# A change to a kernel

A Trainium2 kernel in raw Bass. Each change is traced through the code before it is run; then its result is given, and at the end why.

## The inputs

From the reference program:

~~~python
D_MODEL = 2048
BATCH = 1
SEQ = 256
DEPTH = 1
D_MIX = D_MODEL
MLSTM_WIDTH = D_MIX // 2
MLSTM_HEADS = 4
MLSTM_HEAD_DIM = MLSTM_WIDTH // MLSTM_HEADS
MLSTM_CHUNK = 128
CONV_WIDTH = 4
S5_WIDTH = D_MIX - MLSTM_WIDTH
S5_GROUP = 16
S5_GROUPS = S5_WIDTH // S5_GROUP
S5_STATE = 64
S5_DT_MIN = 1e-3
S5_DT_MAX = 1e-1
PEER_HEADS = 8
PEER_NKEYS = 128
PEER_EXPERTS = PEER_NKEYS * PEER_NKEYS
PEER_TOPK = 16
PEER_QDIM = 256
PEER_BLOCK = 128
RMS_EPS = 1e-6
N_IN = 4 * MLSTM_WIDTH + 2 * MLSTM_HEADS + S5_WIDTH
HEAD_DIM = 128
SB_HEADS = 6
SB_BLOCK = 128
DIL_GROUPS = ((128, 1), (512, 4), (2048, 16))
DIL_HEADS_PER_GROUP = 2
DIL_HEADS = DIL_HEADS_PER_GROUP * len(DIL_GROUPS)
GLA_HEADS = 4
GLA_DK = 128
GLA_DV = 256
GLA_GATE_RANK = 16
GLA_GATE_TAU = 16.0
GLA_CHUNK = 64
N_BRANCH = 3
D_FF = -(-8 * D_MODEL // (3 * 256)) * 256
N_MOD = 6
EPS = 1e-6
SB_W = SB_HEADS * HEAD_DIM
DIL_W = DIL_HEADS * HEAD_DIM
DIL_OUT_W = DIL_HEADS_PER_GROUP * HEAD_DIM
def setup_inputs(seed=0):
    out = dict(first_inputs(seed))
    for name, value in second_inputs(seed + 1).items():
        if name != "x":
            out[name + "_2"] = value
    return out
def setup_inputs(seed=0):
    import zlib
    import numpy as np
    out = dict(_drawn_inputs(seed))
    spreads = {}
    factors = {'s5_lambda_re': 47.088,
     'norm1_gain_2': 8.0,
     'norm2_gain_2': 8.0,
     'sb_q_gain_2': 34.215,
     'sb_k_gain_2': 30.419,
     'dil_q_gain_2': 8.0,
     'dil_k_gain_2': 8.0,
     'b_gla_a_2': 8.0,
     'gla_out_gain_2': 8.0}
    for name, (base, spread) in spreads.items():
        noise = np.random.default_rng([zlib.crc32(name.encode()), seed]).standard_normal(out[name].shape)
        drawn = base * np.exp(spread * noise) if base else spread * noise
        out[name] = __import__('jax').numpy.asarray(drawn.astype(out[name].dtype))
    for name, factor in factors.items():
        out[name] = (out[name] * factor).astype(out[name].dtype)
    return out
~~~

## The kernel

This version passes the check below. Parts that the changes do not touch are left out, as marked.

~~~python
import math
from contextlib import ExitStack
import numpy as np
import concourse.bass as bass
from concourse import mybir
from concourse.alu_op_type import AluOpType as ALU
F32 = mybir.dt.float32
F32R = mybir.dt.float32r
U32 = mybir.dt.uint32
ACT = mybir.ActivationFunctionType
AX = mybir.AxisListType.X
P = 128
NB = 512
KS = 4
SLOTS = 4
PARTS = 2
# ... lines 17 to 20 left out
def build(nc, a, out):
    T, D = a["x"].shape[1:]
    TT = T // P
    KD = D // P
    EPS = 1e-6
    W = a["mlstm_norm_g"].shape[1]
    H = a["b_gates"].shape[1] // 2
    DH = W // H
# ... lines 29 to 53 left out
    FF = a["w_ffn_out_2"].shape[1]
    NMOD = 6
    assert TT == 2 and HD == P and TC * SC == TILES and PS * 2 == P
    ctx = ExitStack()
    with ctx:
        def sb(name, shape, dt=F32):
            return ctx.enter_context(nc.sbuf_tensor(name, shape, dt))
        phase_sems = []
        def sem(name):
            phase_sems.append(nc.alloc_semaphore(name=name))
            return phase_sems[-1]
# ... lines 65 to 68 left out
        ps = [ctx.enter_context(nc.psum_tensor(f"bank{i}", [P, NB], F32)) for i in range(8)]
# ... lines 70 to 74 left out
        def place_at(name, words, dt=F32, at=None):
            if at is None:
                at = taken_at[0]
                taken_at[0] += words
            assert at + words <= ARENA, (name, at + words - ARENA)
            return nc.alloc_sbuf_tensor_at(name, [P, words], dt, offset=base + 4 * at), at
        SLAB = KS * NB
        ring_, ring_at = place_at("ring", SLOTS * SLAB)
        ring_low_, _ = place_at("ring_low", SLOTS * SLAB, F32R, ring_at)
        high_, parts_at = place_at("slab_high", PARTS * SLAB, F32R)
        low_, low_at = place_at("slab_low", PARTS * SLAB, F32R)
        parts_, _ = place_at("parts_scratch", 2 * PARTS * SLAB, F32, parts_at)
        spare, _ = place_at("slab_low_scratch", PARTS * SLAB, F32, low_at)
        res_, _ = place_at("res", TT * D)
        aTh_, aT_at = place_at("left_high", KD * T, F32R)
        aTl_, _ = place_at("left_low", KD * T, F32R)
        aTs, _ = place_at("left_scratch", 2 * KD * T, F32, aT_at)
        ident, _ = place_at("ident", P)
        ones, _ = place_at("ones", P)
        upto, _ = place_at("upto", P)
        causal, _ = place_at("causal", P)
        small, _ = place_at("small", 256)
        POOL = ARENA - taken_at[0] - TT * D
        pool, pool_at = place_at("pool", POOL)
        nat_, _ = place_at("nat", TT * D)
        def view(ap, shape):
            names = "abcd"[:len(shape)]
            return ap.rearrange(f"p ({' '.join(names)}) -> p {' '.join(names)}", **dict(zip(names, shape)))
# ... lines 103 to 106 left out
        res, nat = view(res_[:, :], [TT, D]), view(nat_[:, :], [TT, D])
        aTh, aTl = view(aTh_[:, :], [KD, T]), view(aTl_[:, :], [KD, T])
# ... lines 109 to 112 left out
            def take(self, *shape):
                n = int(np.prod(shape))
                ap = self.tensor[:, self.at:self.at + n]
                self.at += n
                assert self.at <= self.tensor.shape[1], self.at
                return view(ap, shape) if len(shape) > 1 else ap
        landed = [ctx.enter_context(nc.semaphore(f"slab_landed{i}")) for i in range(SLOTS)]
        slabs_used = ctx.enter_context(nc.semaphore("slabs_used"))
        high_done = ctx.enter_context(nc.semaphore("slab_high_parts"))
        low_done = ctx.enter_context(nc.semaphore("slab_low_parts"))
# ... lines 123 to 133 left out
        OB = D // NB
# ... lines 135 to 174 left out
        (FRONT, W_OUT, ADA_N, PEER_Q, ADA_R, MIX, GATES, BRANCH, W_OUT2, FFN_IN, FFN_OUT) = range(11)
        SECTIONS = [
            Section(len(front), 1, front_slab),
            Section(OB, 4, plain(a["w_out"][0])),
            Section(ROWS_NORM2, 4, plain(w_ada, FIRST_NORM2 * NB)),
            Section(PH * 2 * HALF // NB, 4, plain(a["peer_wq"][0])),
            Section(ROWS_ROUTE, 4, plain(w_ada, (ROWS - ROWS_ROUTE) * NB)),
# ... lines 182 to 188 left out
        first_slab = [0]
# ... lines 190 to 201 left out
        def split_index(g):
            return g - whole_before[g]
# ... lines 204 to 245 left out
        def slab(pe, g, outs, lhs, k0, start, stop):
            pe.wait_ge(low_done, split_index(g) + 1)
            last = slab_products(split_index(g) % PARTS, outs, lhs, k0, start, stop)
            last.then_inc(slabs_used, 1)
# ... lines 250 to 257 left out
        def slab_products(part, outs, lhs, k0, start, stop, ks=range(KS)):
# ... lines 259 to 268 left out
        def high_part(act, g, i=None):
# ... lines 270 to 276 left out
        def low_part(eng, g, i=None):
            n, up = split_index(g), 0 if i is None else i * 8
            eng.wait_ge(high_done, up + (n + 1))
            dst = ring_low[:, g % SLOTS] if is_in_place(g) else low[:, n % PARTS]
            eng.tensor_tensor(dst, ring[:, g % SLOTS], high[:, n % PARTS].bitcast(F32), ALU.subtract)\
               .then_inc(low_done, 1)
# ... lines 283 to 317 left out
        def modulate(pe, g, row, bank, first=True, final=True):
# ... lines 319 to 327 left out
        def high_left(n, b):
            return nc.scalar.copy(aTh[:, 2 * n:2 * n + 2, :].rearrange("p k t -> p (k t)"), ps[b][:, :])
        def low_left(n, b):
            c = slice(2 * n, 2 * n + 2)
            return nc.vector.tensor_tensor(aTl[:, c, :].rearrange("p k t -> p (k t)"), ps[b][:, :],
                                           aTh[:, c, :].rearrange("p k t -> p (k t)").bitcast(F32), ALU.subtract)
# ... lines 334 to 348 left out
                def then(ins):
                    ins.then_inc(s_const, 1)
                    n[0] += 1
                    g.wait_ge(s_const, n[0])
# ... lines 353 to 382 left out
            def _(act):
                act.wait_ge(s_sz, 1)
                act.wait_ge(s_cl, 16)
                nc.scalar.activation(spread[:, :, 31], stat[:, 0:KD], ACT.Silu).then_inc(s_cs, 1)
                act.wait_ge(s_cs, 1)
        def norm_phase(name, gain, scale=None, shift=None, dst=None, transposed=True, split=True, modulation=None, more=None):
# ... lines 389 to 393 left out
            s_hi, s_lo, s_mod = sem(name + "_high"), sem(name + "_low"), sem(name + "_modulation")
# ... lines 395 to 423 left out
                    def then(ins):
                        ins.then_inc(s_step, 1)
                        c[0] += 1
                        dve.wait_ge(s_step, c[0])
# ... lines 428 to 474 left out
        place = Places(pool)
# ... lines 476 to 562 left out
            def _(sp):
                later_loads(sp)
                stream_on(sp, U0, U0 + 8)
                sp.wait_ge(s_late, 64)
# ... lines 567 to 655 left out
                def then(ins):
                    ins.then_inc(s_lin, 1)
                    c[0] += 1
                    dve.wait_ge(s_lin, c[0])
# ... lines 660 to 745 left out
            def _(sp):
                stream_on(sp, S0, O0)
            @block.gpsimd
            def _(g):
                for c in range(1, SC):
                    if c >= 2:
                        g.wait_ge(s_st, c - 1)
                    tables(g, c)
# ... lines 754 to 808 left out
                def then(ins):
                    ins.then_inc(s_v5, 1)
                    n[0] += 1
                    dve.wait_ge(s_v5, n[0])
# ... lines 813 to 879 left out
            def _(sp):
                sp.dma_start(ng_row, a["mlstm_norm_g"][0].partition_broadcast(P)).then_inc(s_ngl, 16)
                stream_on(sp, O0, O0 + 4)
                sp.dma_start(res, a["x"][0].rearrange("(t p) d -> p t d", p=P)).then_inc(s_x, 16)
                stream_on(sp, O0 + 4, len(front))
                sp.wait_ge(s_x, 32)
# ... lines 886 to 889 left out
                def then(ins, mark=None):
                    ins.then_inc(s_m, 1)
                    n[0] += 1
                    m[mark] = n[0]
                    dve.wait_ge(s_m, n[0])
# ... lines 895 to 1173 left out
                def _(sp):
                    stream(sp, sec)
                @block.tensor
                def _(pe):
                    linear(pe, sec, [taken])
                @block.scalar
                def _(act):
                    high_blocks(act, sec, lambda b: None)
                @block.vector
                def _(dve):
                    def add(b):
                        dve.wait_ge(slabs_used, g0 + 4 * (b + 1))
                        for t in range(TT):
                            dst = res[:, t, b * NB:(b + 1) * NB]
                            nc.vector.tensor_tensor(dst, ps[(b % 2) * TT + t][:, :], dst, ALU.add).then_inc(taken, 1)
# ... lines 1189 to 1191 left out
        place = Places(pool)
# ... lines 1193 to 1212 left out
        def project_rows(name, sec, dst, more_sp=None):
# ... lines 1214 to 1217 left out
                def _(sp):
                    if more_sp:
                        more_sp(sp)
                    stream(sp, sec)
                @block.tensor
                def _(pe):
                    linear(pe, sec, taken)
# ... lines 1225 to 1230 left out
                def _(act):
                    high_blocks(act, sec, evac(act, nc.scalar.copy, 0))
                @block.vector
                def _(dve):
                    low_blocks(dve, sec, evac(dve, nc.vector.tensor_copy, 1))
# ... lines 1236 to 1243 left out
            def _(g):
                g.iota(iota16, pattern=[[1, TOPK]], base=0, channel_multiplier=0,
                       allow_small_or_imprecise_dtypes=True).then_inc(s_io, 1)
# ... lines 1247 to 1277 left out
            def _(dve):
                dve.wait_ge(s_skT, 1)
                nc.vector.tensor_copy(skT, view(ps[7][:, 0:2 * P], [2, P])).then_inc(s_skc, 1)
                dve.wait_ge(s_sc, 1)
                for b in range(4):
                    nc.vector.tensor_copy(aTs[:, b * NB:(b + 1) * NB], ps[b][:, :])
# ... lines 1284 to 1286 left out
        mod = nc.dram_tensor("modulation", (NMOD * D,), F32, kind="Internal").ap()
        mods = [mod[i * D:(i + 1) * D] for i in range(NMOD)]
        HB = HK // GB
        DKH = 2 * SBH + 2 * DLH
        place = Places(pool)
        sb_v, dil_v = place.take(TT, SBW), place.take(TT, DLW)
        gla_v, gla_r = place.take(TT, GV), place.take(TT, GV)
        oT_at = place.at
        sb_qk, dil_qk, gla_qk = place.take(TT, 2 * SBW), place.take(TT, 2 * DLW), place.take(TT, 2 * GK)
        oTh = view(place_at("mixed_high", KD * T, F32R, pool_at + oT_at)[0][:, :], [KD, T])
# ... lines 1297 to 1309 left out
        def pieces(b, t):
            at, out_, lo, hi = 0, [], b * NB, (b + 1) * NB
# ... lines 1312 to 1321 left out
        squares = [(parts_[:, 0:D], parts_[:, D:2 * D]), (rows_[0], rows_[1])]
# ... lines 1323 to 1332 left out
        s_sq, s_y, s_var, s_rt, s_rec = (sem("final_squares"), sem("final_gained"), sem("final_variances"),
                                         sem("final_roots"), sem("final_reciprocals"))
        s_res, s_nat, s_tr = sem("final_scaled"), sem("mix_normed"), sem("mix_transposed")
        s_hi, s_lo = sem("mix_left_high"), sem("mix_left_low")
        s_wa, s_ap = sem("rank_columns_landed"), sem("rank_products")
        s_pt = [sem("mix_taken_act"), sem("mix_taken_dve")]
        s5_, g0 = SECTIONS[MIX], first_slab[MIX]
# ... lines 1340 to 1349 left out
        with nc.Block() as block:
            @block.vector
            def _(dve):
                v = nc.vector
                n = [0]
                def then(ins):
                    ins.then_inc(s_r, 1)
                    n[0] += 1
                    dve.wait_ge(s_r, n[0])
# ... lines 1359 to 1413 left out
                def dots_of(t, lo, hi):
                    q = 2 * t
                    with dve.Fori(lo, hi) as i:
                        for r in range(GB):
                            dve.wait_ge(s_row[r], i * 16 + 16 * (q * HB + 1))
                            v.tensor_tensor_reduce(out=rows_[r], in0=rows_[r], in1=nat[:, t, :], scale=1.0,
                                                   scalar=0.0, op0=ALU.mult, op1=ALU.add,
                                                   accum_out=dots[:, r:r + 1]).then_inc(s_free, 1)
# ... lines 1422 to 1456 left out
                def normed(t, k):
# ... lines 1458 to 1466 left out
                def left_low(t, k):
                    ks, tok = slice(k * KS, (k + 1) * KS), slice(t * P, (t + 1) * P)
# ... lines 1469 to 1539 left out
            def _(g):
                def half(q, i, p, first):
                    t = q // 2
                    src = (a["peer_v"] if q % 2 else a["peer_u"])[0]
# ... lines 1544 to 1647 left out
        gate0, GATE_BLOCKS = first_slab[GATES], 3 * OB
        SPILLED = GATE_BLOCKS - 3
# ... lines 1650 to 1652 left out
        s_gate, s_spill = sem("gates_done"), sem("gates_spilled")
        at = {"SP": 0, "PE": 0, "ACT": 0, "DVE": 0}
        def gate_loads(sp, end):
            for m in range(at["SP"], end):
                b = m // 4 - 1
                if m % 4 == 0 and 0 <= b < SPILLED:
                    sp.wait_ge(s_gate, b + 1)
# ... lines 1660 to 1662 left out
        def gate_highs(act, end):
            for n in range(at["ACT"], end):
                if n % 4 == 1 and 0 <= n // 4 - 1 < GATE_BLOCKS:
                    sigmoid(act, n // 4 - 1)
                high_part(act, gate0 + n)
            at["ACT"] = end
        def sigmoid(act, b):
            act.wait_ge(slabs_used, gate0 + 4 * b + 4)
            if 0 < b < SPILLED:
                act.wait_ge(s_spill, 16 * b)
            for t in range(TT):
                dst = staged[:, t * NB:(t + 1) * NB] if b < SPILLED else last_gates[:, b - SPILLED, t, :]
                last = nc.scalar.activation(dst, ps[6 + t][:, :], ACT.Sigmoid)
            last.then_inc(s_gate, 1)
        def gate_lows(dve, end):
            for n in range(at["DVE"], end):
                low_part(dve, gate0 + n)
            at["DVE"] = end
        def gate_slabs(pe, end):
            for n in range(at["PE"], end):
                b, j = divmod(n, 4)
                if j == 0 and b:
                    pe.wait_ge(s_gate, b)
                pe.wait_ge(low_done, split_index(gate0 + n) + 1)
# ... lines 1687 to 1690 left out
                last.then_inc(slabs_used, 1)
            at["PE"] = end
        def in_place_product(g, k, o, lh, ll, first, final):
            hi = high[:, split_index(g) % PARTS, k, :]
            nc.tensor.matmul(o, lh, hi, start=first, stop=False)
            nc.tensor.matmul(o, lh, ring_low[:, g % SLOTS, k, :], start=False, stop=False)
            return nc.tensor.matmul(o, ll, hi, start=False, stop=final)
# ... lines 1698 to 1705 left out
        with nc.Block() as block:
            @block.sync
            def _(sp):
                gate_loads(sp, 8)
            @block.vector
            def _(dve):
                v = nc.vector
                n = [0]
                def then(ins, mark=None):
                    ins.then_inc(s_hs, 1)
                    n[0] += 1
                    hmarks[mark] = n[0]
                    dve.wait_ge(s_hs, n[0])
                def copy_pair(m):
                    dve.wait_ge(s_hT, m + 1)
                    for j in range(2):
                        _, _, dst, hh, gcol = heads[2 * m + j]
                        src = ps[m % 4][:, j * T:(j + 1) * T]
# ... lines 1724 to 1752 left out
            def _(act):
                def copy_pair(m):
                    act.wait_ge(s_hT, m + 1)
                    for j in range(2):
                        _, _, dst, hh, gcol = heads[2 * m + j]
                        src = ps[m % 4][:, j * T:(j + 1) * T]
# ... lines 1759 to 1768 left out
                nc.scalar.activation(qk_ss, qk_ss, ACT.Sqrt).then_inc(s_hr, 1)
# ... lines 1770 to 1775 left out
            def _(pe):
                for m in range(len(heads) // 2):
                    src = heads[2 * m][0]
                    if m and m % 4 == 0:
                        gate_slabs(pe, 4 + m // 4)
                    if src is not gla_qk:
                        pe.wait_ge(s_hn, 1 if src is sb_qk else 2)
# ... lines 1783 to 1798 left out
        with nc.Block() as block:
            @block.sync
            def _(sp):
                gate_loads(sp, 14)
# ... lines 1803 to 1815 left out
                def then(ins, mark=None):
                    ins.then_inc(s_ss, 1)
                    n[0] += 1
                    sm[mark] = n[0]
                    dve.wait_ge(s_ss, n[0])
# ... lines 1821 to 1852 left out
            def _(act):
# ... lines 1854 to 1862 left out
                for h in range(SBH):
                    act.wait_ge(s_so, h + 1)
                    nc.scalar.copy(oTh[:, h, :], ps[h][:, 0:T]).then_inc(s_oc, 1)
# ... lines 1866 to 1905 left out
        with nc.Block() as block:
            @block.sync
            def _(sp):
                gate_loads(sp, 21)
            @block.gpsimd
            def _(g):
                di = dist.bitcast(mybir.dt.int32)
                for c, d in enumerate(parts):
                    g.iota(di[:, d], pattern=[[-1, d.stop - d.start]], base=c * P, channel_multiplier=1).then_inc(s_di, 1)
# ... lines 1915 to 1918 left out
                def then(ins, mark=None):
                    ins.then_inc(s_ds, 1)
                    n[0] += 1
                    dk[mark] = n[0]
                    dve.wait_ge(s_ds, n[0])
# ... lines 1924 to 1982 left out
            def _(act):
                gate_highs(act, 18)
                act.wait_ge(s_ds, dk["max"])
                for h in range(DLH):
                    for c, d in enumerate(parts):
                        nc.scalar.activation(lg[:, h, d], lg[:, h, d], ACT.Exp, bias=dneg[:, h, c:c + 1],
                                             accum_out=dsum[:, h, c:c + 1]).then_inc(s_df, 1)
# ... lines 1990 to 1995 left out
                for j in range(DHG):
                    act.wait_ge(s_do, j + 1)
                    nc.scalar.copy(oTh[:, SBH + j, :], ps[obank[j]][:, 0:T]).then_inc(s_df, 1)
# ... lines 1999 to 2050 left out
        with nc.Block() as block:
            @block.sync
            def _(sp):
                sp.dma_start(ga_w[0:GR, :], a["w_gla_a_2"][0]).then_inc(s_gl_, 16)
                sp.dma_start(ga_b, a["b_gla_a_2"][0].partition_broadcast(P)).then_inc(s_gl_, 16)
                sp.dma_start(ggain, a["gla_out_gain_2"][0].partition_broadcast(P)).then_inc(s_gl_, 16)
                gate_loads(sp, 36)
                sp.wait_ge(s_gl_, 48)
# ... lines 2059 to 2071 left out
                def then(ins, mark=None):
                    ins.then_inc(s_gs, 1)
                    n[0] += 1
                    gm[mark] = n[0]
                    dve.wait_ge(s_gs, n[0])
# ... lines 2077 to 2163 left out
            def _(act):
# ... lines 2165 to 2175 left out
                gate_highs(act, 34)
                act.wait_ge(s_gs, gm["ss"])
                nc.scalar.activation(gss, gss, ACT.Sqrt).then_inc(s_gf, 1)
                nc.scalar.activation(gla_r, gla_r, ACT.Silu).then_inc(s_gf, 1)
                gate_highs(act, 36)
                for m in range(4):
                    act.wait_ge(s_gT2, m + 1)
                    k = SBH + DHG + 2 * m
                    nc.scalar.copy(oTh[:, k:k + 2, :].rearrange("p k t -> p (k t)"), ps[m][:, :]).then_inc(s_gc, 1)
                gate_highs(act, 38)
            @block.tensor
            def _(pe):
                for t in range(TT):
                    last = nc.tensor.transpose(ps[0][0:GR, t * P:(t + 1) * P], a_nat[:, t, :], ident[:, :])
# ... lines 2190 to 2200 left out
                for h in range(GH):
                    o, hs = ps[3 + h // 2], slice(h * P, (h + 1) * P)
# ... lines 2203 to 2208 left out
                for lv in range(LV + 1):
# ... lines 2210 to 2213 left out
                    for t in range(TT if lv < LV else 1):
                        for h in range(GH):
                            js, is_ = slice(t * P, (t + 1) * P), slice(t * P, (t + 1) * P)
                            if lv == LV:
                                is_ = slice(P, T)
# ... lines 2219 to 2234 left out
                for m in range(4):
                    for j in range(4):
                        k, t = 2 * m + j // 2, j % 2
                        last = nc.tensor.transpose(ps[m][:, j * P:(j + 1) * P], og[:, t, k * P:(k + 1) * P], ident[:, :])
                    last.then_inc(s_gT2, 1)
                gate_slabs(pe, 36)
        y = nat
        sg = [view(pool[:, at_:at_ + 3 * TT * NB], [3, TT, NB]) for at_ in (0, 3 * TT * NB, T2_at)] + [last_gates]
        ytmp = view(pool[:, 6 * TT * NB:7 * TT * NB], [TT, NB])
        assert 7 * TT * NB <= oT_at and OB == 4
        s_ga, s_free_bank = sem("gated_steps"), sem("branch_products_taken")
# ... lines 2246 to 2251 stand in the diff
                def read_back(n):
                    sp.wait_ge(s_spill, 16 * 3 * (n + 1))
                    sp.dma_start(sg[n].rearrange("p i t n -> p i (t n)"),
# ... lines 2255 to 2257 left out
                read_back(1)
                gate_loads(sp, 44)
                read_back(2)
# ... lines 2261 to 2268 stand in the diff
                        g = gate0 + B0 + 4 * nb + j
                        pe.wait_ge(low_done, split_index(g) + 1)
# ... lines 2271 to 2288 stand in the diff
                n = [0]
                def then(ins):
                    ins.then_inc(s_ga, 1)
                    n[0] += 1
                    dve.wait_ge(s_ga, n[0])
                def gate(nb, i):
                    dst, u = y[:, :, nb * NB:(nb + 1) * NB], 3 * nb + i
                    dve.wait_ge(slabs_used, gate0 + B0 + 4 * nb + ends[i] // KS + 1)
                    if nb < 3:
                        dve.wait_ge(s_back[nb], 16)
# ... lines 2299 to 2337 stand in the diff
                                         sem(name + "_stored"))
            s, g0 = SECTIONS[sec], first_slab[sec]
            out_v = out[0].rearrange("(t p) d -> p t d", p=P)
            with nc.Block() as block:
                @block.sync
                def _(sp):
                    sp.dma_start(gate_row, gate_row_src.partition_broadcast(P)).then_inc(s_row_, 16)
                    stream(sp, sec)
                    if store:
                        for b in range(s.blocks):
                            sp.wait_ge(s_gr2, b + 1)
                            c = slice(b * NB, (b + 1) * NB)
                            sp.dma_start(out_v[:, :, c], res[:, :, c]).then_inc(s_st, 16)
                        sp.wait_ge(s_st, 16 * s.blocks)
                @block.tensor
                def _(pe):
                    for b in range(s.blocks):
                        if b >= 2:
                            pe.wait_ge(s_gr, b - 1)
                        for j in range(s.per):
                            slab(pe, g0 + s.per * b + j, [(ps[(b % 2) * TT + t][:, :], t) for t in range(TT)], lhs,
                                 KS * j, j == 0, j == s.per - 1)
                @block.scalar
                def _(act):
                    high_blocks(act, sec, lambda b: None)
                @block.vector
                def _(dve):
                    def add(b):
                        if b == 0:
                            dve.wait_ge(s_row_, 16)
                        c = slice(b * NB, (b + 1) * NB)
                        dve.wait_ge(slabs_used, g0 + s.per * (b + 1))
                        for t in range(TT):
                            last = nc.vector.tensor_tensor(gtmp[:, b % 2, t, :], ps[(b % 2) * TT + t][:, :],
                                                           gate_row[:, c], ALU.mult)
                        last.then_inc(s_gr, 1)
# ... lines 2374 to 2476 stand in the diff
        "s5_b_re", "s5_b_im", "s5_c_re", "s5_c_im", "s5_d", "s5_glu_w", "w_out", "norm2_g", "peer_wq", "peer_subkeys",
        "peer_u", "peer_v", "final_g", "c_2", "w_ada_2", "b_ada_2", "norm1_gain_2", "norm2_gain_2", "w_in_2",
        "sb_q_gain_2", "sb_k_gain_2", "dil_q_gain_2", "dil_k_gain_2", "w_gla_a_2", "b_gla_a_2", "gla_out_gain_2",
# ... lines 2480 to 2496 left out
~~~

## The check

Each version is built for the chip and then run in the instruction-level simulator with its race detector on. The run must end, and the outputs must be finite and agree with the reference within bounds. A version can fail by a data race, a semaphore race, a deadlock, NaN or inf, wrong values, a read of memory that it has not written, or a refusal by the build. The simulator fills memory that was never written with NaN and refuses most reads of bytes that still belong to an earlier tile.

## Change 1, to the kernel above

~~~diff
--- before.py
+++ after.py
@@ -2246,6 +2246,32 @@
         s_back = [sem(f"gates_read_back{n}") for n in range(3)]
         B0 = 4 * GATE_BLOCKS
         ends = [sum(br_rows[:i + 1]) - 1 for i in range(3)]
+        BANKS = 3
+        gw, gf, nf = first_slab[W_OUT2], first_slab[FFN_IN], split_index(first_slab[FFN_IN])
+        place = Places(pool)
+        mix_gate, mix_tmp, norm_gain = place.take(D), place.take(2, TT, NB), place.take(D)
+        assert place.at <= 6 * TT * NB
+        place = Places(pool, oT_at)
+        norm_scale, norm_shift = place.take(D), place.take(D)
+        assert place.at <= oT_at + 2 * KD * T
+        place = Places(small, 64)
+        parts_of_squares, squares_of, var_of, root_of, inverse_of = (place.take(TT, OB), place.take(TT), place.take(TT),
+                                                                     place.take(TT), place.take(TT))
+        FC = FF // P
+        hTh = view(place_at("hidden_high", FC * T, F32R, pool_at)[0][:, :], [FC, T])
+        hTl = view(place_at("hidden_low", FC * T, F32R, pool_at + FC * T)[0][:, :], [FC, T])
+        prod_ = view(place_at("hidden_rows", TT * NB, F32, pool_at + 2 * FC * T)[0][:, :], [TT, NB])
+        pairs = SECTIONS[FFN_IN].blocks // 2
+        s_fa, s_fu, s_fT = sem("ffn_gates"), sem("ffn_products"), sem("ffn_transposed")
+        s_fh, s_fl = sem("ffn_high"), sem("ffn_low")
+        s_y, s_yT, s_yh, s_yl = sem("mixed_chunks"), sem("mixed_transposed"), sem("mixed_left_high"), sem("mixed_left_low")
+        s_mg, s_rows = sem("mixer_gate_landed"), sem("norm_rows_landed")
+        s_gr, s_gr2, s_sq = sem("mixer_gated"), sem("mixer_added"), sem("mixer_squares")
+        s_var, s_rt = sem("norm_variances"), sem("norm_roots")
+        s_n, s_nT = sem("norm_chunks"), sem("norm_transposed")
+        s_nh, s_nl = sem("norm_left_high"), sem("norm_left_low")
+        def chunk_of(src, t, n):
+            return src[:, t, n * NB:(n + 1) * NB]
         with nc.Block() as block:
             @block.sync
             def _(sp):
@@ -2261,8 +2287,60 @@
                 gate_loads(sp, B0 + 4 * OB)
                 for n in range(3):
                     sp.wait_ge(s_back[n], 16)
+                sp.wait_ge(s_free_bank, 6)
+                sp.dma_start(mix_gate, mods[2].partition_broadcast(P)).then_inc(s_mg, 16)
+                sp.dma_start(norm_gain, a["norm2_gain_2"][0].partition_broadcast(P)).then_inc(s_rows, 16)
+                sp.wait_ge(slabs_used, gw)
+                sp.dma_start(norm_scale, mods[4].partition_broadcast(P)).then_inc(s_rows, 16)
+                sp.dma_start(norm_shift, mods[3].partition_broadcast(P)).then_inc(s_rows, 16)
+                stream(sp, W_OUT2)
+                stream(sp, FFN_IN)
             @block.tensor
             def _(pe):
+                def y_transposes(n):
+                    pe.wait_ge(s_y, n + 1)
+                    if n == 0:
+                        pe.wait_ge(s_gate, GATE_BLOCKS)
+                    else:
+                        pe.wait_ge(s_yl, TT * n)
+                    for t in range(TT):
+                        for j in range(KS):
+                            last = nc.tensor.transpose(ps[6 + t][:, j * P:(j + 1) * P],
+                                                       y[:, t, (KS * n + j) * P:(KS * n + j + 1) * P], ident[:, :])
+                        last.then_inc(s_yT, 1)
+                def norm_transposes(n, t):
+                    pe.wait_ge(s_n, TT * n + t + 1)
+                    if n >= 2:
+                        pe.wait_ge(s_nl, TT * (n - 2) + t + 1)
+                    for j in range(KS):
+                        last = nc.tensor.transpose(ps[4 + n % 2 * TT + t][:, j * P:(j + 1) * P],
+                                                   nat[:, t, (KS * n + j) * P:(KS * n + j + 1) * P], ident[:, :])
+                    last.then_inc(s_nT, 1)
+                def hidden_transposes(i):
+                    pe.wait_ge(s_fu, i * 1)
+                    for k in range(4):
+                        for t in range(TT):
+                            last = nc.tensor.transpose(ps[4 + k // 2][:, (k % 2) * T + t * P:(k % 2) * T + (t + 1) * P],
+                                                       prod_[:, t, k * P:(k + 1) * P], ident[:, :])
+                    last.then_inc(s_fT, 1)
+                def pair(i, first, second=False):
+                    for p in range(2):
+                        for j in range(4):
+                            m = 4 * p + j
+                            if first and p == 0:
+                                for t in range(TT):
+                                    norm_transposes(j, t)
+                                pe.wait_ge(s_nl, TT * j + TT)
+                            if not first and p == 0 and j == 0:
+                                pe.wait_ge(s_fa, i * 1)
+                            if not first and p == 0 and j == 2:
+                                if not second:
+                                    pe.wait_ge(s_fl, i * 1 - 1)
+                                hidden_transposes(i)
+                            pe.wait_ge(low_done, i * 8 + (nf + m + 1))
+                            last = slab_products((nf + m) % PARTS, [(ps[2 * p + t][:, :], t) for t in range(TT)],
+                                                 left, 4 * j, j == 0, j == 3)
+                            last.then_inc(slabs_used, 1)
                 gate_slabs(pe, B0)
                 for nb in range(OB):
                     for j in range(4):
@@ -2271,18 +2349,95 @@
                         for kk in range(KS):
                             i, k = br_chunks[KS * j + kk]
                             u = 3 * nb + i
-                            if k == 0 and u == 3:
-                                pe.wait_ge(s_gate, GATE_BLOCKS)
-                            if k == 0 and u >= 4:
-                                pe.wait_ge(s_free_bank, u - 3)
+                            if k == 0 and u >= BANKS:
+                                pe.wait_ge(s_free_bank, u - BANKS + 1)
                             for t in range(TT):
                                 tok = slice(t * P, (t + 1) * P)
-                                last = in_place_product(g, kk, ps[u % 4 * TT + t][:, :], oTh[:, KS * j + kk, tok],
+                                last = in_place_product(g, kk, ps[u % BANKS * TT + t][:, :], oTh[:, KS * j + kk, tok],
                                                         oTl[:, KS * j + kk, tok], k == 0, k == br_rows[i] - 1)
                         last.then_inc(slabs_used, 1)
+                        if nb and j == 1:
+                            y_transposes(nb - 1)
+                for b in range(OB):
+                    if b < 2:
+                        pe.wait_ge(s_free_bank, 10 + b)
+                    else:
+                        pe.wait_ge(s_gr, b - 1)
+                    for j in range(4):
+                        if b == 0:
+                            if j == 2:
+                                y_transposes(3)
+                            pe.wait_ge(s_yl, TT * j + TT)
+                        slab(pe, gw + 4 * b + j, [(ps[(b % 2) * TT + t][:, :], t) for t in range(TT)], left,
+                             KS * j, j == 0, j == 3)
+                pair(0, True)
+                pair(1, False, True)
+                with pe.Fori(2, pairs) as i:
+                    pair(i, False)
+                pe.wait_ge(s_fl, pairs - 1)
+                hidden_transposes(pairs)
             @block.scalar
             def _(act):
-                gate_highs(act, B0 + 4 * OB)
+                def y_highs(n):
+                    for t in range(TT):
+                        act.wait_ge(s_yT, TT * n + t + 1)
+                        nc.scalar.copy(aTh[:, KS * n:KS * n + KS, t * P:(t + 1) * P], view(ps[6 + t][:, :], [KS, P]))\
+                          .then_inc(s_yh, 1)
+                def squares(b):
+                    act.wait_ge(s_gr2, b + 1)
+                    for t in range(TT):
+                        nc.scalar.activation(chunk_of(nat, t, b), chunk_of(res, t, b), ACT.Square,
+                                             accum_out=parts_of_squares[:, t, b:b + 1]).then_inc(s_sq, 1)
+                def norm_highs(n, t):
+                    act.wait_ge(s_nT, TT * n + t + 1)
+                    nc.scalar.copy(aTh[:, KS * n:KS * n + KS, t * P:(t + 1) * P],
+                                   view(ps[4 + n % 2 * TT + t][:, :], [KS, P])).then_inc(s_nh, 1)
+                def silu(i):
+                    act.wait_ge(slabs_used, i * 8 + (gf + 4))
+                    if not isinstance(i, int) or i:
+                        act.wait_ge(s_fT, i * 1)
+                    for t in range(TT):
+                        last = nc.scalar.activation(prod_[:, t, :], ps[t][:, :], ACT.Silu)
+                    last.then_inc(s_fa, 1)
+                def highs(i):
+                    act.wait_ge(s_fT, i + 1)
+                    for k in range(2):
+                        last = nc.scalar.copy(hTh[:, bass.ds(i * 4 + 2 * k, 2), :], view(ps[4 + k][:, :], [2, T]))
+                    last.then_inc(s_fh, 1)
+                def pair(i, first):
+                    for m in range(PARTS if first else 0, 8):
+                        if m == 6:
+                            silu(i)
+                        if m == 4 and not first:
+                            highs(i - 1)
+                        high_part(act, gf + m, None if isinstance(i, int) else i)
+                        if first and m < 4:
+                            for t in range(TT):
+                                norm_highs(m, t)
+                gate_highs(act, B0 + 4)
+                for nb in range(1, OB):
+                    gate_highs(act, B0 + 4 * nb + 4)
+                    y_highs(nb - 1)
+                for m in range(SECTIONS[W_OUT2].n):
+                    if m % 4 == 3 and m > 4:
+                        squares(m // 4 - 1)
+                    high_part(act, gw + m)
+                    if m == 2:
+                        y_highs(3)
+                act.wait_ge(s_sq, TT)
+                nc.scalar.activation(root_of[:, 0:1], parts_of_squares[:, 0, 0:1], ACT.Sqrt)
+                high_part(act, gf)
+                high_part(act, gf + 1)
+                squares(3)
+                act.wait_ge(s_var, 1)
+                nc.scalar.activation(root_of, var_of, ACT.Sqrt).then_inc(s_rt, 1)
+                for n in range(2):
+                    for t in range(TT):
+                        norm_highs(n, t)
+                pair(0, True)
+                with act.Fori(1, pairs) as i:
+                    pair(i, False)
+                highs(pairs - 1)
             @block.vector
             def _(dve):
                 v = nc.vector
@@ -2299,39 +2454,106 @@
                     else:
                         dve.wait_ge(s_gate, GATE_BLOCKS)
                     for t in range(TT):
-                        last = v.tensor_tensor((dst if i == 0 else ytmp)[:, t, :], ps[u % 4 * TT + t][:, :],
+                        last = v.tensor_tensor((dst if i == 0 else ytmp)[:, t, :], ps[u % BANKS * TT + t][:, :],
                                                sg[nb][:, i, t, :], ALU.mult)
                     last.then_inc(s_free_bank, 1)
                     dve.wait_ge(s_free_bank, u + 1)
-                    if i:
+                    if i == 1:
                         then(v.tensor_tensor(dst, dst, ytmp, ALU.add))
+                    if i == 2:
+                        v.tensor_tensor(dst, dst, ytmp, ALU.add).then_inc(s_y, 1)
+                def y_lows(n):
+                    for t in range(TT):
+                        dve.wait_ge(s_yh, TT * n + t + 1)
+                        c = slice(KS * n, KS * n + KS)
+                        v.tensor_tensor(aTl[:, c, t * P:(t + 1) * P], view(ps[6 + t][:, :], [KS, P]),
+                                        aTh[:, c, t * P:(t + 1) * P].bitcast(F32), ALU.subtract).then_inc(s_yl, 1)
+                def add(b):
+                    if b == 0:
+                        dve.wait_ge(s_mg, 16)
+                    c = slice(b * NB, (b + 1) * NB)
+                    dve.wait_ge(slabs_used, gw + 4 * (b + 1))
+                    for t in range(TT):
+                        last = v.tensor_tensor(mix_tmp[:, b % 2, t, :], ps[(b % 2) * TT + t][:, :], mix_gate[:, c], ALU.mult)
+                    last.then_inc(s_gr, 1)
+                    dve.wait_ge(s_gr, b + 1)
+                    v.tensor_tensor(res[:, :, c], res[:, :, c], mix_tmp[:, b % 2], ALU.add).then_inc(s_gr2, 1)
+                def normed(n, t):
+                    c = slice(n * NB, (n + 1) * NB)
+                    then(v.scalar_tensor_tensor(nat[:, t, c], res[:, t, c], inverse_of[:, t:t + 1], norm_gain[:, c],
+                                                ALU.mult, ALU.mult))
+                    v.tensor_tensor(nat[:, t, c], nat[:, t, c], norm_shift[:, c], ALU.add).then_inc(s_n, 1)
+                def norm_lows(n):
+                    for t in range(TT):
+                        dve.wait_ge(s_nh, TT * n + t + 1)
+                        c = slice(KS * n, KS * n + KS)
+                        v.tensor_tensor(aTl[:, c, t * P:(t + 1) * P], view(ps[4 + n % 2 * TT + t][:, :], [KS, P]),
+                                        aTh[:, c, t * P:(t + 1) * P].bitcast(F32), ALU.subtract).then_inc(s_nl, 1)
+                def product(i):
+                    dve.wait_ge(s_fa, i + 1)
+                    dve.wait_ge(slabs_used, i * 8 + (gf + 8))
+                    for t in range(TT):
+                        last = v.tensor_tensor(prod_[:, t, :], prod_[:, t, :], ps[2 + t][:, :], ALU.mult)
+                    last.then_inc(s_fu, 1)
+                def lows(i):
+                    dve.wait_ge(s_fh, i + 1)
+                    for k in range(2):
+                        c = bass.ds(i * 4 + 2 * k, 2)
+                        last = v.tensor_tensor(hTl[:, c, :], view(ps[4 + k][:, :], [2, T]), hTh[:, c, :].bitcast(F32),
+                                               ALU.subtract)
+                    last.then_inc(s_fl, 1)
+                def pair(i):
+                    for m in range(8):
+                        if m == 2:
+                            product(i - 1)
+                        if m == 4:
+                            lows(i - 1)
+                        low_part(dve, gf + m, i)
                 for nb in range(OB):
                     gate_lows(dve, B0 + 4 * nb + 4)
+                    if nb:
+                        y_lows(nb - 1)
                     gate(nb, 0)
                     gate(nb, 1)
-                    gate_lows(dve, min(B0 + 4 * nb + 6, B0 + 4 * OB))
+                    if nb < OB - 1:
+                        gate_lows(dve, B0 + 4 * nb + 6)
+                    else:
+                        low_part(dve, gw)
                     gate(nb, 2)
-        def transposed(name, src):
-            s_tr, s_hi = sem(name + "_transposed"), sem(name + "_high")
-            with nc.Block() as block:
-                @block.tensor
-                def _(pe):
-                    for n in range(8):
-                        for j in range(4):
-                            k, t = 2 * n + j // 2, j % 2
-                            last = nc.tensor.transpose(ps[n][:, j * P:(j + 1) * P], src[:, t, k * P:(k + 1) * P],
-                                                       ident[:, :])
-                        last.then_inc(s_tr, 1)
-                @block.scalar
-                def _(act):
-                    for n in range(8):
-                        act.wait_ge(s_tr, n + 1)
-                        high_left(n, n).then_inc(s_hi, 1)
-                @block.vector
-                def _(dve):
-                    for n in range(8):
-                        dve.wait_ge(s_hi, n + 1)
-                        low_left(n, n)
+                for m in range(1, SECTIONS[W_OUT2].n):
+                    if m % 4 == 2 and m >= 4:
+                        add(m // 4 - 1)
+                    low_part(dve, gw + m)
+                    if m == 2:
+                        y_lows(3)
+                    if m == 8:
+                        dve.wait_ge(s_rows, 48)
+                        then(v.tensor_scalar(norm_scale, norm_scale, 1.0, None, ALU.add))
+                    if m == 11:
+                        then(v.tensor_tensor(norm_gain, norm_gain, norm_scale, ALU.mult))
+                low_part(dve, gf)
+                add(3)
+                low_part(dve, gf + 1)
+                dve.wait_ge(s_sq, TT * OB)
+                then(v.tensor_reduce(squares_of, parts_of_squares, AX, ALU.add))
+                v.tensor_scalar(var_of, squares_of, 1.0 / D, EPS, ALU.mult, ALU.add).then_inc(s_var, 1)
+                dve.wait_ge(s_rt, 1)
+                then(v.reciprocal(inverse_of, root_of))
+                normed(0, 0)
+                normed(0, 1)
+                for q in range(1, OB):
+                    normed(q, 0)
+                    norm_lows(q - 1)
+                    if q == 3:
+                        low_part(dve, gf + 2)
+                    normed(q, 1)
+                norm_lows(3)
+                for m in range(3, 8):
+                    low_part(dve, gf + m)
+                with dve.Fori(1, pairs) as i:
+                    pair(i)
+                product(pairs - 1)
+                lows(pairs - 1)
         def gated_residual(name, sec, lhs, gate_row_src, place, store=False):
             gate_row, gtmp = place.take(D), place.take(2, TT, NB)
             s_row_, s_gr, s_gr2, s_st = (sem(name + "_gate_landed"), sem(name + "_gated"), sem(name + "_added"),
@@ -2374,103 +2596,6 @@
                         dve.wait_ge(s_gr, b + 1)
                         nc.vector.tensor_tensor(res[:, :, c], res[:, :, c], gtmp[:, b % 2], ALU.add).then_inc(s_gr2, 1)
                     low_blocks(dve, sec, add)
-        transposed("y", nat)
-        gated_residual("mixer", W_OUT2, left, mods[2], Places(pool))
-        norm_phase("norm2b", a["norm2_gain_2"][0], mods[4], mods[3])
-        FC = FF // P
-        hTh = view(place_at("hidden_high", FC * T, F32R, pool_at)[0][:, :], [FC, T])
-        hTl = view(place_at("hidden_low", FC * T, F32R, pool_at + FC * T)[0][:, :], [FC, T])
-        prod_ = view(place_at("hidden_rows", TT * NB, F32, pool_at + 2 * FC * T)[0][:, :], [TT, NB])
-        g0 = first_slab[FFN_IN]
-        n0 = split_index(g0)
-        pairs = SECTIONS[FFN_IN].blocks // 2
-        s_fa, s_fu, s_fT = sem("ffn_gates"), sem("ffn_products"), sem("ffn_transposed")
-        s_fh, s_fl = sem("ffn_high"), sem("ffn_low")
-        with nc.Block() as block:
-            @block.sync
-            def _(sp):
-                stream(sp, FFN_IN)
-            @block.tensor
-            def _(pe):
-                def transposes(i):
-                    pe.wait_ge(s_fu, i * 1)
-                    for k in range(4):
-                        for t in range(TT):
-                            last = nc.tensor.transpose(ps[4 + k // 2][:, (k % 2) * T + t * P:(k % 2) * T + (t + 1) * P],
-                                                       prod_[:, t, k * P:(k + 1) * P], ident[:, :])
-                    last.then_inc(s_fT, 1)
-                def pair(i, first, second=False):
-                    for p in range(2):
-                        for j in range(4):
-                            m = 4 * p + j
-                            if not first and p == 0 and j == 0:
-                                pe.wait_ge(s_fa, i * 1)
-                            if not first and p == 0 and j == 2:
-                                if not second:
-                                    pe.wait_ge(s_fl, i * 1 - 1)
-                                transposes(i)
-                            pe.wait_ge(low_done, i * 8 + (n0 + m + 1))
-                            last = slab_products((n0 + m) % PARTS, [(ps[2 * p + t][:, :], t) for t in range(TT)],
-                                                 left, 4 * j, j == 0, j == 3)
-                            last.then_inc(slabs_used, 1)
-                pair(0, True)
-                pair(1, False, True)
-                with pe.Fori(2, pairs) as i:
-                    pair(i, False)
-                pe.wait_ge(s_fl, pairs - 1)
-                transposes(pairs)
-            @block.scalar
-            def _(act):
-                def silu(i):
-                    act.wait_ge(slabs_used, i * 8 + (g0 + 4))
-                    if not isinstance(i, int) or i:
-                        act.wait_ge(s_fT, i * 1)
-                    for t in range(TT):
-                        last = nc.scalar.activation(prod_[:, t, :], ps[t][:, :], ACT.Silu)
-                    last.then_inc(s_fa, 1)
-                def highs(i):
-                    act.wait_ge(s_fT, i + 1)
-                    for k in range(2):
-                        last = nc.scalar.copy(hTh[:, bass.ds(i * 4 + 2 * k, 2), :], view(ps[4 + k][:, :], [2, T]))
-                    last.then_inc(s_fh, 1)
-                def pair(i, first):
-                    for m in range(8):
-                        if m == 6:
-                            silu(i)
-                        if m == 4 and not first:
-                            highs(i - 1)
-                        high_part(act, g0 + m, None if isinstance(i, int) else i)
-                pair(0, True)
-                with act.Fori(1, pairs) as i:
-                    pair(i, False)
-                highs(pairs - 1)
-            @block.vector
-            def _(dve):
-                def product(i):
-                    dve.wait_ge(s_fa, i + 1)
-                    dve.wait_ge(slabs_used, i * 8 + (g0 + 8))
-                    for t in range(TT):
-                        last = nc.vector.tensor_tensor(prod_[:, t, :], prod_[:, t, :], ps[2 + t][:, :], ALU.mult)
-                    last.then_inc(s_fu, 1)
-                def lows(i):
-                    dve.wait_ge(s_fh, i + 1)
-                    for k in range(2):
-                        c = bass.ds(i * 4 + 2 * k, 2)
-                        last = nc.vector.tensor_tensor(hTl[:, c, :], view(ps[4 + k][:, :], [2, T]),
-                                                       hTh[:, c, :].bitcast(F32), ALU.subtract)
-                    last.then_inc(s_fl, 1)
-                def pair(i, first):
-                    for m in range(8):
-                        if not first and m == 2:
-                            product(i - 1)
-                        if not first and m == 4:
-                            lows(i - 1)
-                        low_part(dve, g0 + m, None if isinstance(i, int) else i)
-                pair(0, True)
-                with dve.Fori(1, pairs) as i:
-                    pair(i, False)
-                product(pairs - 1)
-                lows(pairs - 1)
         gated_residual("ffn", FFN_OUT, lambda k, t: (hTh[:, k, t * P:(t + 1) * P], hTl[:, k, t * P:(t + 1) * P]), mods[5],
                        Places(aTs), store=True)
 _INS = ["x", "norm1_g", "w_in", "b_gates", "conv_qk_w", "mlstm_norm_g", "s5_lambda_re", "s5_lambda_im", "s5_log_dt",
~~~

### Trace

**1. Inventory, in diff order.**
- Hunk 1: `BANKS = 3`. New views are `mix_gate`, `mix_tmp`, `norm_gain` at pool 0, `norm_scale`, `norm_shift` at `oT_at`, and five statistics at `small` 64. The hidden-row views move up, and 15 new semaphores appear.
- Hunk 2, SP: four row loads on `s_mg`/`s_rows`, then both weight streams.
- PE: `y_transposes` (banks 6, 7), `norm_transposes` (4 to 7), branch sums in banks 0 to 5, W_OUT2 in 0 to 3, FFN pairs in 0 to 3.
- ACT: `y_highs`, `squares`, `norm_highs`, an early Sqrt, and pair 0 starting at slab 2.
- DVE: `gate` ends in `s_y`; then `y_lows`, `add`, `normed`, `norm_lows` and the FFN work.
- Hunk 3 removes the transposing block, the mixer residual, the norm phase and the separate FFN block, with their barriers.

**2. Pool bytes.** `mix_gate` holds 2048 words, `mix_tmp` 2·2·512 = 2048 and `norm_gain` 2048, so they end at 6144 = 6·TT·NB. The assert holds with equality. `sg[0]` and `sg[1]` fill 0..6144 and `ytmp` 6144..7168. `oT_at` is 2·(768+768+1024+1024) = 7168, so `norm_scale` and `norm_shift` fill 7168..11264.
Can the first two DMAs overwrite live gates? SP has passed `s_back` for all three, then `sp.wait_ge(s_free_bank, 6)`. The sixth increment is the multiply of gate(1,2), the last reader of `sg[1]`. The later pair waits `slabs_used >= gw`, after the last matmul on `oTh`/`oTl`. `T2_at` is left out.

**3. Branch banks.** u=0,1,2 use banks 0/1, 2/3, 4/5. u=3 waits `s_free_bank >= 1`, u=4 waits 2, u=11 waits 9; each is exactly the gate three units earlier. The dropped `s_gate` wait for u=3 protected banks 6/7, which the sums no longer touch. `y_transposes(0)` now carries `pe.wait_ge(s_gate, GATE_BLOCKS)`, so the sigmoids have finished reading those banks. This also puts the old gate products that read `aTh` before `y_highs` overwrites it, because matmuls complete in order.

**4. Does the y interleaving deadlock?** At nb=1, PE runs slabs 0 and 1, then waits `s_y >= 1` from gate(0,2). That gate needs only nb=0's slab 3. DVE's preceding `gate_lows(B0+6)` needs highs of slabs 4 and 5, which need slabs 2 and 3 used; both are free. ACT issues the highs of slabs 4 to 7 before `y_highs(0)`; slab 7 needs slab 5 used, and slab 5 increments before the transposes. DVE then does `y_lows(0)`, giving `s_yl` 2. At nb=2, `y_transposes(1)` waits `s_yl >= 2`. At nb=3 it waits 4, met by `y_lows(1)` in DVE's nb=2. The chain moves.

**5. The last branch trip.** DVE runs gate(3,0), gate(3,1), `low_part(dve, gw)`, gate(3,2). SP loads slab gw only after `slabs_used >= gw - 3`. Is that circular? PE needs the lows through the last branch slab, all issued at the start of DVE's nb=3, and `s_free_bank` 9, met by gate(2,2). It does not need gate(3,2). ACT reaches high gw after `y_highs(2)`, fed at PE's nb=3, j=1. No circle.
`low_part(gw)` also writes half of the `low` buffer, which is aliased by `spare`. If `staged` (1024 words) and `last_gates` (3072) lie there, gate(3,2) still needs the last 1024 of `last_gates`. With an even split index the low lands in the first 2048 words, clear of that row under either order of the two. Their placement and the parity are in left-out lines, so no fault is shown.

**6. W_OUT2.** Banks 0/1 were last read by u=9 and 2/3 by u=10; the waits 10 and 11 match. At b=0, j=0 and j=1 need `s_yl` 2 and 4, already met. At j=2 `y_transposes(3)` needs `s_y` 4 and `s_yl` 6. ACT runs `y_highs(3)` after high gw+2, and DVE runs `y_lows(3)` after low gw+2; both are reachable because slabs gw and gw+1 do not depend on chunk 3. j=3 needs 8. b=2 waits `s_gr >= 1`: `add(0)` sits at m=6, ahead of low gw+6, and waits for `s_mg` 16 and for slabs 0 to 3. `squares(0)` at ACT m=7 waits `s_gr2` 1. The middle trips have the same slack.

**7. `nat` and `res`.** `squares` overwrites `nat` while it is still y? `squares(0)` follows `y_highs(3)`, which waited `s_yT` 8, so every transpose is complete. `normed` starts after `s_sq >= 8`, which orders it behind the squares and the final `res` add. `mix_tmp` slots are rewritten two blocks later, behind the `s_gr` wait of the `add` between, whose increment sits on a VectorE multiply issued after the slot's last read.

**8. Norm rows and statistics.** `s_rows` gets 3×16 = 48 and is waited at 48 only, so no partial count is trusted. `norm_scale+1`, then the gain product, are each behind `then`. Shift is `mods[3]` and scale `mods[4]`, as in the removed call. The early Sqrt reads a column covered by `s_sq >= 2`; its write to `root_of` precedes the real Sqrt through `squares(3)`, `s_sq`, `s_var`. Reduce, variance, root and reciprocal each have a wait.

**9. Norm into FFN.** Do ACT and DVE meet PE in order? ACT finishes highs gf, gf+1, `squares(3)`, the root, then norm_highs 0 and 1. DVE runs normed(1,0), norm_lows(0), normed(1,1), so PE gets `s_nl` 2 and uses slab gf. norm_lows(1) gives 4 and slab gf+1 runs. At j=2, `s_n` 6 arrives after normed(2,1); ACT's high gf+2 needs slab gf, done, and precedes norm_highs(2). norm_lows(2) comes in q=3, followed by low gf+2. At j=3, `s_n` 8 follows; banks 6/7 wait `s_nl` 3 and 4. ACT high gf+3 needs slab gf+1, then norm_highs(3), norm_lows(3), low gf+3. No cycle.

**10. Reuse after the removed barriers.** Banks 4/5 for n=0 were freed by gate(3,2), through `s_y` 4. Banks 6/7 for n=1 were freed by `s_yl` 8. Banks 0 to 3 for FFN come after `s_n` 1, hence after `add(3)`. `hidden_transposes(1)` comes after `s_nl` 8. `aTh` is rewritten only after a norm transpose, which PE issues after all W_OUT2 products. `hTh` is 44·256 = 11264 words and covers the norm rows; `highs(0)` waits `s_fT` 1, later than every `normed`. `prod_` at 22528 lies above them.

**11. FFN loop.** ACT highs gf, gf+1 and then m=2..7 are eight; DVE lows gf, gf+1, gf+2 and 3..7 are eight. So the `i*8` offsets hold for i=1, the middle, and i=10 of 11. The tail `highs(10)`, `product(10)`, `lows(10)` and `hidden_transposes(11)` is unchanged.

**12. Weighing.** Counts, banks and reuse close on printed lines. The riskiest new access is `low_part(dve, gw)` ahead of gate(3,2), placed after the gates that consume the first rows, with its half chosen by an unseen parity. Next is the `hTh` overlay, closed by `act.wait_ge(s_fT, i + 1)`. The forecast is a pass.

Verdict before the run: it passes the check (chance of passing: 77 in 100).

### Result

The version passed the check. It also gave the right result on a Trainium2 chip.

## Why change 1 passed

A near version deadlocked:

~~~text
DeadlockException: Deadlock detected!
simulate(): machine quiescent with 48 timeline(s) still parked — deadlock:
  core 0 I-10688: parked on SemWait { wait: SyncWait { sync_type: semaphore, id: 106, ant_name: Some("slab_low_parts"), wait_mode: sem_ge_imm, wait_value: Some(159), wait_reg: None }, receive_overhead_ns: 29 }
  core 0
~~~

From that version to this one:

~~~diff
--- before.py
+++ after.py
@@ -2366,5 +2366,5 @@
                     for j in range(4):
                         if b == 0:
-                            if j == 3:
+                            if j == 2:
                                 y_transposes(3)
                             pe.wait_ge(s_yl, TT * j + TT)
@@ -2423,7 +2423,8 @@
                         squares(m // 4 - 1)
                     high_part(act, gw + m)
-                    if m == 1:
+                    if m == 2:
                         y_highs(3)
-                nc.scalar.activation(root_of, inverse_of, ACT.Sqrt)
+                act.wait_ge(s_sq, TT)
+                nc.scalar.activation(root_of[:, 0:1], parts_of_squares[:, 0, 0:1], ACT.Sqrt)
                 high_part(act, gf)
                 high_part(act, gf + 1)
@@ -2520,10 +2521,10 @@
                         low_part(dve, gw)
                     gate(nb, 2)
-                low_part(dve, gw + 1)
-                y_lows(3)
-                for m in range(2, SECTIONS[W_OUT2].n):
+                for m in range(1, SECTIONS[W_OUT2].n):
                     if m % 4 == 2 and m >= 4:
                         add(m // 4 - 1)
                     low_part(dve, gw + m)
+                    if m == 2:
+                        y_lows(3)
                     if m == 8:
                         dve.wait_ge(s_rows, 48)
~~~

The tightest place is the fourth y chunk inside W_OUT2's first block. PE runs slabs `gw` and `gw+1`, which need `s_yl` 4 at most, then `if j == 2:` calls `y_transposes(3)`. That call needs `s_y` 4 and `s_yl` 6 but no part of slab `gw+2`. ACT issues high `gw+2` and then `y_highs(3)`; DVE issues low `gw+2` and then `y_lows(3)`. So nothing that PE needs before it issues those transposes sits behind the chunk on ACT or DVE.

In the near version PE called `y_transposes(3)` at `j == 3`, after slab `gw+2`, whose products wait on `low_done`. ACT ran `y_highs(3)` after `m == 1`, ahead of high `gw+2`; DVE ran `y_lows(3)` ahead of low `gw+2`. PE waited for that low, the low for its high, and ACT for PE's transposes: a closed cycle. The message parks an instruction on `slab_low_parts` at 159. Likely that is PE's wait for slab `gw+2`; the message does not name the engine.

The rule comes from the code: each engine queue issues in order, so a wait must not stand ahead of what its own release needs. The near version's early Sqrt read `inverse_of` before its `reciprocal`; what that alone would do is not run.

The trace in hindsight. Step 6 decided it: the transposes at j=2, with `y_highs(3)` after high gw+2 and `y_lows(3)` after low gw+2, is the order the near version lacked. That slabs gw and gw+1 do not depend on chunk 3 holds in both versions. Step 1 misnumbers the hunks: the diff has five, and the removals stand in the fourth and fifth.

Step 12 ranked `low_part(dve, gw)` as riskiest, while the neighbouring version broke at step 6's place.

Step 5 rested on left-out lines for `staged`, `last_gates` and the parity. If 159 is the wait for slab `gw+2`, `split_index(gw)` is 156, even, as step 5 assumed. The simulator's pass settles that doubt for its checks, and the correct result on the chip shows no harm there. Step 2 left `T2_at` open, but u=11's wait for `s_free_bank` 9 puts the third gate row's last read before `slabs_used` reaches `gw`.

To carry over. When phases are merged by interleaving one chain's transposes, highs and lows with streamed slabs on three in-order queues, check for each slab that no engine waits on the chain ahead of the high or low part that the transposing engine needs first.
